# A change to a kernel

A Trainium2 kernel in raw Bass. Each change is traced through the code before it is run; then its result is given, and at the end why.

## The inputs

From the reference program:

~~~python
D_MODEL = 1024
BATCH = 1
SEQ = 512
DEPTH = 1
CHUNK = 64
Q_BLOCK = 128
SB_HEADS = 8
SB_HEAD_DIM = 64
SB_WIDTH = SB_HEADS * SB_HEAD_DIM
RET_HEADS = 4
RET_KEY_DIM = 128
RET_VALUE_DIM = 128
RET_QK_WIDTH = RET_HEADS * RET_KEY_DIM
RET_V_WIDTH = RET_HEADS * RET_VALUE_DIM
D_FF = 4 * D_MODEL
RMS_EPS = 1e-6
GN_EPS = 1e-5
ROPE_BASE = 10000.0
SPLIT_SIZES = (SB_WIDTH, SB_WIDTH, SB_WIDTH,
               RET_QK_WIDTH, RET_QK_WIDTH, RET_V_WIDTH, RET_V_WIDTH,
               D_MODEL, D_MODEL)
SPLIT_POINTS = tuple(int(p) for p in np.cumsum(SPLIT_SIZES)[:-1])
W_IN_COLS = int(sum(SPLIT_SIZES))
kernel_name = "sandwich_macaron_stickbreak_retention_hybrid"
_drawn_inputs = setup_inputs
def setup_inputs(seed: int = 0) -> dict:
    key = jax.random.key(seed)
    ks = jax.random.split(key, 20)
    def dense(k, fan_in, fan_out):
        return jax.random.normal(k, (DEPTH, fan_in, fan_out), jnp.float32) * fan_in ** -0.5
    def gain(k):
        return 1.0 + 0.02 * jax.random.normal(k, (DEPTH, D_MODEL), jnp.float32)
    return {
        "x": jax.random.normal(ks[0], (BATCH, SEQ, D_MODEL), jnp.float32),
        "g_ffn1_pre": gain(ks[1]),
        "g_ffn1_post": gain(ks[2]),
        "w_ffn1_gate": dense(ks[3], D_MODEL, D_FF),
        "w_ffn1_up": dense(ks[4], D_MODEL, D_FF),
        "w_ffn1_down": dense(ks[5], D_FF, D_MODEL),
        "g_mix_pre": gain(ks[6]),
        "w_in": dense(ks[7], D_MODEL, W_IN_COLS),
        "w_proj_sb": dense(ks[8], SB_WIDTH, D_MODEL),
        "w_proj_ret": dense(ks[9], RET_V_WIDTH, D_MODEL),
        "w_out": dense(ks[10], D_MODEL, D_MODEL),
        "g_mix_post": gain(ks[11]),
        "g_ffn2_pre": gain(ks[12]),
        "g_ffn2_post": gain(ks[13]),
        "w_ffn2_gate": dense(ks[14], D_MODEL, D_FF),
        "w_ffn2_up": dense(ks[15], D_MODEL, D_FF),
        "w_ffn2_down": dense(ks[16], D_FF, D_MODEL),
    }
def setup_inputs(seed=0):
    import zlib
    import numpy as np
    out = dict(_drawn_inputs(seed))
    spreads = {}
    factors = {'g_ffn1_pre': 2.904,
     'g_ffn1_post': 4.391,
     'g_mix_post': 11.022,
     'g_ffn2_pre': 19.849,
     'g_ffn2_post': 33.831}
    for name, (base, spread) in spreads.items():
        noise = np.random.default_rng([zlib.crc32(name.encode()), seed]).standard_normal(out[name].shape)
        drawn = base * np.exp(spread * noise) if base else spread * noise
        out[name] = __import__('jax').numpy.asarray(drawn.astype(out[name].dtype))
    for name, factor in factors.items():
        out[name] = (out[name] * factor).astype(out[name].dtype)
    return out
~~~

## The kernel

This version passes the check below. Parts that the changes do not touch are left out, as marked.

~~~python
from contextlib import ExitStack
import numpy as np
import concourse.bass as bass
from concourse import mybir
ALU = mybir.AluOpType
ACT = mybir.ActivationFunctionType
F32 = mybir.dt.float32
F32R = mybir.dt.float32r
P = 128
T = 512
D = 1024
KD = D // P
TT = T // P
# ... lines 14 to 20 left out
UNIT = KD * P
SLOTS = 4
AHEAD = 2
HALF = T // 2
KH = KD // 2
PRODUCTS = 7
NG = NF // 2
PE_ORDER = (1, 2, 6, 7, 5, 4, 3)
SPLIT_ORDER = (1, 2, 7, 6, 5, 4, 3)
DOWN_ORDER = (1, 7, 6, 4, 5, 2, 3)
DOWN_UNITS = 8
CHUNKS = 4
LEFT = 3
PLACE = {7: 0, 5: 1, 4: 2, 3: 3, 1: 4, 2: 5, 6: 6}
RAW11, RAW21, RAW12, RAW22 = range(4)
FIRST_SPLITS = ((RAW11, 0, UNIT), (RAW21, 0, UNIT // 2), (RAW21, UNIT // 2, UNIT // 2), (RAW12, 0, UNIT // 2),
                (RAW12, UNIT // 2, UNIT // 2), (RAW22, 0, UNIT // 2), (RAW22, UNIT // 2, UNIT // 2))
FIRST_FREE = {1: 5, 2: 5, 6: 6}
def made(p, m):
    return p * PRODUCTS + PE_ORDER.index(m) + 1
def splits(p, m):
    return p * PRODUCTS + SPLIT_ORDER.index(m) + 1
U_UP1 = 0
U_DOWN1 = U_UP1 + PRODUCTS * NG
U_V = U_DOWN1 + PRODUCTS * DOWN_UNITS
U_HEADS = U_V + 8
U_MERGE = U_HEADS + 5 * PAIRS
U_OUT = U_MERGE + 4 * KD
U_UP2 = U_OUT + KD
U_DOWN2 = U_UP2 + PRODUCTS * NG
# ... lines 51 to 57 stand in the diff
CONST_BYTES = 2080
LINE = 2048
def constants():
    p = np.arange(P)
# ... lines 62 to 117 left out
    events, at = fill[:lead], lead
# ... lines 119 to 127 left out
        at = upto
# ... lines 129 to 143 left out
def build(nc, x, gains, w_gate1, w_up1, w_down1, w_in, w_proj_sb, w_proj_ret, w_out,
          w_gate2, w_up2, w_down2, const, decay_t, rope_t, x_mid, out):
    with ExitStack() as ctx:
# ... lines 147 to 149 left out
        def place(name, shape, dt=F32, at=None):
            size = -(-int(np.prod(shape[1:])) * 4 // 32) * 32
            off = top[0] if at is None else at
            if at is None:
                top[0] += size
            assert off + size <= ARENA, (name, off + size)
            return nc.alloc_sbuf_tensor_at(name, shape, dt, offset=base + off), off + size
# ... lines 157 to 163 left out
        x_tok, _ = place("x_tok", [P, TT, D])
        h_at = top[0]
        h_hi, _ = place("h_hi", [P, KD, T], F32R)
        h_lo, _ = place("h_lo", [P, KD, T], F32R)
        w_raw, _ = place("w_raw", [P, SLOTS, UNIT])
# ... lines 169 to 177 left out
        act, ea = place("act", [P, 2, 2, NG, HALF], at=act_at)
# ... lines 179 to 183 left out
        assert e == h_at
        a1_hi, e = place("a1_hi", [P, KD, HALF], F32R, at=h_at)
# ... lines 186 to 192 left out
        s3_hi, e = place("s3_hi", [P, KH, HALF], F32R, at=ea)
# ... lines 194 to 197 left out
        m1_c, e = place("m1_c", [P, T], at=e1)
        u2_c, e = place("u2_c", [P, T], at=e)
        assert e <= small_at
# ... lines 201 to 208 stand in the diff
            l_lo.append(place(f"l_lo{i}", [P, CHUNKS, HALF], F32R, at=e + UNIT * 4)[0])
            e += 2 * UNIT * 4
        assert e <= act_at
        d_m1, e = place("d_m1", [P, 2, T], at=ea)
# ... lines 213 to 215 left out
        assert e <= small_at
# ... lines 217 to 220 left out
        b22_hi, e = place("b22_hi", [P, UNIT], F32R, at=e)
        a21_hi, e = place("a21_hi", [P, KH, HALF], F32R, at=act_at + quarter + 4096)
        b22_lo, e = place("b22_lo", [P, UNIT], F32R, at=act_at + quarter + 12288)
# ... lines 224 to 263 left out
        ps = ctx.enter_context(nc.psum_tensor("ps", [P, 8, T], F32))
        def sem(name):
            return ctx.enter_context(nc.semaphore(name))
        raw_full = [sem(f"raw_full{i}") for i in range(SLOTS)]
        w_hi_done, w_lo_done, unit_done = sem("w_hi_done"), sem("w_lo_done"), sem("unit_done")
        ident_in, const_in, tables_in = sem("ident_in"), sem("const_in"), sem("tables_in")
        x_in = [sem(f"x_in{t}") for t in range(TT)]
        g_in = [sem(f"g_in{i}") for i in range(6)]
        y_ready, y_squared, y_std, y_rstd, y_scaled, x_done = (
            sem("y_ready"), sem("y_squared"), sem("y_std"), sem("y_rstd"), sem("y_scaled"), sem("x_done"))
        x_squared, x_std, x_rstd, xn_done, xt_done, h_hi_done, h_lo_done = (
            sem("x_squared"), sem("x_std"), sem("x_rstd"), sem("xn_done"), sem("xt_done"), sem("h_hi_done"),
            sem("h_lo_done"))
        silu_done, a_done = sem("silu_done"), sem("a_done")
        f_sum, l_hi_done, l_lo_done = sem("f_sum"), sem("l_hi_done"), sem("l_lo_done")
        r_load = [sem(f"r_load{q}") for q in range(DOWN_UNITS)]
        r_full = [sem(f"r_full{q}") for q in range(DOWN_UNITS)]
# ... lines 281 to 288 stand in the diff
        t_done, copied, summed = sem("t_done"), sem("copied"), sem("summed")
        x_left = [sem("x_left0"), sem("x_left1")]
        v_ready, v_copied = sem("v_ready"), sem("v_copied")
        q_hi_done, q_lo_done, rope_mul, rope_done, g_copied = (
            sem("q_hi_done"), sem("q_lo_done"), sem("rope_mul"), sem("rope_done"), sem("g_copied"))
        z_ready, l_step, sp_raw, sp_ready, cum_done, s_done = (
            sem("z_ready"), sem("l_step"), sem("sp_raw"), sem("sp_ready"), sem("cum_done"), sem("s_done"))
# ... lines 296 to 302 stand in the diff
            sem("gn_copied"), sem("gn_squared"), sem("gn_var"), sem("gn_std"))
        gate_abs, gate_exp, gate_ln, gate_log, gate_scaled, gate_made = (
            sem("gate_abs"), sem("gate_exp"), sem("gate_ln"), sem("gate_log"), sem("gate_scaled"), sem("gate_made"))
        gn_v, or_hi_done, or_lo_done = sem("gn_v"), sem("or_hi_done"), sem("or_lo_done")
        sig_done, tm_done, m_done, m_hi_done, m_lo_done = (
            sem("sig_done"), sem("tm_done"), sem("m_done"), sem("m_hi_done"), sem("m_lo_done"))
        out_stored = sem("out_stored")
# ... lines 310 to 338 left out
        def unit_cols(u):
            return half_units(u - U_MERGE) if U_MERGE <= u < U_OUT else UNIT
        def bank_pair(t):
            return ps[:, 2 * t:2 * t + 2, :]
        def tok(t):
            return slice(t * P, (t + 1) * P)
# ... lines 345 to 352 left out
        def bank_cols(bank):
            return ps[:, bank, :].rearrange("p (f t) -> p f t", f=2)
        def left_of(m, c):
# ... lines 356 to 362 stand in the diff
            return ps[:, first:first + 3:2, :]
        N_T = 4 * (NG - 1)
        T_ORDER = (7, 6, 4, 5)
# ... lines 366 to 370 left out
        def _(sp_eng):
            def load(u, slot, src, cols=UNIT):
                sp_eng.wait_ge(w_lo_done, u - (SLOTS - 1))
                dst = w_raw[:, slot, 0:cols].rearrange("p (k c) -> p k c", k=src.shape[1])
                sp_eng.dma_start(dst, src).then_inc(raw_full[slot], 16)
# ... lines 376 to 381 left out
            def ffn_loads(fi, u0, wg, wu, wd, x_src):
# ... lines 383 to 387 left out
                def fetch(slot, src, used=None):
                    if used is not None:
                        sp_eng.wait_ge(*used)
                    dst = w_raw[:, slot, :].rearrange("p (k c) -> p k c", k=src.shape[1])
                    sp_eng.dma_start(dst, src).then_inc(raw_full[slot], 16)
# ... lines 393 to 397 left out
                for slot in range(SLOTS):
                    wait(sp_eng, w_lo_done, u0 - SLOTS + slot + 1)
# ... lines 400 to 402 left out
                if fi:
                    for t in range(TT):
                        sp_eng.wait_ge(x_done, TT + t + 1)
                        sp_eng.dma_start(x_mid[tok(t), :], x_tok[:, t, :]).then_inc(x_left[t // 2], 16)
# ... lines 407 to 410 left out
                def down_block(m, q):
                    j, d = m
                    return wd.rearrange("(g j p) c -> p g j c", j=2, p=P)[:, 2 * q:2 * q + 2, j, d * T:(d + 1) * T]
                def sum_load(m, q):
                    dst = d_sum[:, q, :].rearrange("p (g c) -> p g c", g=2)
                    sp_eng.dma_start(dst, down_block(m, q)).then_inc(r_load[q], 16)
                sp_eng.wait_ge(t_done, (fi + 1) * N_T)
                def m1_load(i):
                    dst = d_m1_raw[i][:, :].rearrange("p (g c) -> p g c", g=2)
                    sp_eng.dma_start(dst, down_block((0, 0), SLOTS + i)).then_inc(m1_in[i], 16)
                fetch(RAW11, down_block((0, 0), RAW11))
                fetch(RAW21, down_block((0, 0), RAW21))
                sp_eng.wait_ge(comb_done, 8 * fi + 8)
                m1_load(0)
                sp_eng.wait_ge(unit_done, ud - PRODUCTS + PE_ORDER.index(2) + 1)
                for q in range(4):
                    sum_load((0, 1), q)
                fetch(RAW12, down_block((0, 0), RAW12))
                fetch(RAW22, down_block((0, 0), RAW22), (w_lo_done, ud))
                sp_eng.wait_ge(unit_done, ud - PRODUCTS + PE_ORDER.index(7) + 1)
                m1_load(1)
                m1_load(2)
                sp_eng.wait_ge(unit_done, ud - PRODUCTS + PE_ORDER.index(5) + 1)
                sum_load((0, 1), 4)
                sum_load((0, 1), 5)
                sp_eng.wait_ge(unit_done, ud - PRODUCTS + PE_ORDER.index(4) + 1)
# ... lines 437 to 459 stand in the diff
                    fetch(q % SLOTS, down_block((1, q // DOWN_UNITS), q % DOWN_UNITS), (w_lo_done, u + q - SLOTS + 1))
            def first_tile(t):
                sp_eng.dma_start(x_tok[:, t, :], x[tok(t), :]).then_inc(x_in[t], 16)
# ... lines 463 to 466 left out
            u = U_V
# ... lines 468 to 472 left out
            sp_eng.wait_ge(unit_done, U_V)
            sp_eng.dma_start(decay[:, :, :], decay_t).then_inc(tables_in, 16)
            for t in range(TT):
                sp_eng.wait_ge(x_done, t + 1)
                sp_eng.dma_start(x_mid[tok(t), :], x_tok[:, t, :]).then_inc(x_spilled, 16)
            sp_eng.wait_ge(unit_done, U_V + 6)
# ... lines 479 to 487 left out
            sp_eng.wait_ge(x_spilled, 16 * TT)
            sp_eng.wait_ge(s_done, len(sb_tiles))
            sp_eng.wait_ge(gn_v, 2 * PAIRS)
            for t in range(TT):
                sp_eng.dma_start(x_tok[:, t, :], x_mid[tok(t), :]).then_inc(x_back, 16)
# ... lines 493 to 499 left out
            for t in range(TT - 1):
                sp_eng.wait_ge(x_done, 2 * TT + t + 1)
                sp_eng.dma_start(out[tok(t), :], x_tok[:, t, :]).then_inc(out_stored, 16)
            for half in range(2):
                sp_eng.wait_ge(x_done, 3 * TT + half)
                cs = slice(half * T, (half + 1) * T)
                sp_eng.dma_start(out[tok(TT - 1), cs], x_tok[:, TT - 1, cs]).then_inc(out_stored, 16)
            sp_eng.wait_ge(out_stored, 16 * (TT + 1))
        @block.tensor
        def _(pe):
            def evacuated(f):
                kind, p = FILLS[f]
                if kind in ("q", "k"):
                    pe.wait_ge(q_lo_done, 2 * p + "qk".index(kind) + 1)
# ... lines 514 to 607 left out
            def pair(fi, u0, p, par, second=False):
# ... lines 609 to 633 left out
                pe.wait_ge(w_lo_done, p * PRODUCTS + (n0 + 5))
# ... lines 635 to 638 left out
                pe.wait_ge(w_lo_done, p * PRODUCTS + (n0 + 6))
                pe.wait_ge(copied, p * 3 + (c0 + 3))
                product_of(4, B_DOWN)
                pe.wait_ge(w_lo_done, p * PRODUCTS + (n0 + 7))
# ... lines 643 to 656 left out
            def down_unit(fi, ud, u, tiles=(0, 1), last=False):
# ... lines 658 to 660 left out
                first = m in (1, 7, 6) and q == 0
                for g in range(2):
                    cols = slice(g * T, (g + 1) * T)
                    for tile in tiles:
                        o, at = ps[:, down_banks(m)[tile], :], slice(tile * P, (tile + 1) * P)
                        sh, sl = lh[:, 2 * (q % 2) + g, at], ll[:, 2 * (q % 2) + g, at]
                        pe.matmul(o, sh, wh[:, cols], start=first and g == 0, stop=False, skip_group_check=True)
# ... lines 668 to 670 left out
            def down(fi, u0, between):
                ud = u0 + PRODUCTS * NG
                for n in range(PRODUCTS * CHUNKS):
                    m = DOWN_ORDER[n // CHUNKS]
                    if n % CHUNKS == 0:
# ... lines 676 to 678 left out
                        elif m == 4:
                            pe.wait_ge(d_copied, 2 * fi + 2)
                        elif m == 5:
                            pe.wait_ge(d_summed, 4 * fi + 2)
# ... lines 683 to 689 stand in the diff
                            pe.wait_ge(w_lo_done, ud + u + 1)
                            down_unit(fi, ud, u, last=m in (3, 4) and u % DOWN_UNITS == DOWN_UNITS - 1
                                      ).then_inc(unit_done, 1)
                    else:
                        for tile in range(2):
                            for u in (2 * n, 2 * n + 1):
                                if tile == 0:
                                    pe.wait_ge(w_lo_done, ud + u + 1)
# ... lines 698 to 700 left out
                            if tile == 0:
                                mm.then_inc(y_half, 1)
# ... lines 703 to 719 left out
            def values_sb(t):
                pe.wait_ge(h_lo_done, TT + t + 1)
                for j in range(4):
                    u = U_V + j
                    if t == 0:
                        pe.wait_ge(w_lo_done, u + 1)
# ... lines 726 to 733 left out
            def values_r(j, tiles, last):
                u = U_V + 4 + j
                pe.wait_ge(w_lo_done, u + 1)
# ... lines 737 to 872 left out
            for k in range(KD - LAST):
                pe.wait_ge(w_lo_done, U_OUT + k + 1)
# ... lines 875 to 884 left out
            def last_out(t, halves=(0, 1)):
                if halves == (0, 1):
                    for k in range(KD - LAST, KD):
                        if t == 0:
                            pe.wait_ge(w_lo_done, U_OUT + k + 1)
# ... lines 890 to 914 left out
        def _(act_eng):
            act_eng.dma_start(cst[:, 0:MEAN], const[:, 0:MEAN]).then_inc(ident_in, 16)
            act_eng.preload_act_table_set("sqrt_and_others")
            def split(u, slot, turn, cols=UNIT):
                act_eng.wait_ge(raw_full[slot], turn * 16 + 16)
                wait(act_eng, unit_done, u - (SLOTS - 1))
                act_eng.activation(w_hi[slot][:, 0:cols], w_raw[:, slot, 0:cols], ACT.Copy).then_inc(w_hi_done, 1)
            def split_u(u):
                if u < U_END:
                    split(u, u % SLOTS, raw_turn(u), unit_cols(u))
            def y_spread(n, t, last_unit=None):
# ... lines 926 to 933 stand in the diff
                    act_eng.wait_ge(unit_done, last_unit + 1)
                first = n != 1 and t >= 2
                cs = slice(T if first else 0, D)
                act_eng.activation(JUNK[(1, 2, 1)[n]][:, cs], bank_pair(t).rearrange("p b c -> p (b c)")[:, cs], ACT.Square,
                                   accum_out=ssq[:, t:t + 1]).then_inc(y_squared, 1)
                if first:
                    act_eng.wait_ge(y_first, n + t - 1)
                act_eng.wait_ge(y_squared, TT * n + t + 1)
                act_eng.activation(std[:, t:t + 1], ssq[:, t:t + 1], ACT.Sqrt,
                                   bias=v_sum[:, 1, t:t + 1] if first else cst[:, EPS:EPS + 1], scale=1.0 / D
# ... lines 944 to 959 left out
            def stream_hi(n, t):
# ... lines 961 to 965 left out
                else:
                    act_eng.wait_ge(xn_done, TT * n + 2)
                    if n:
                        act_eng.wait_ge(x_left[0], 32)
                    act_eng.activation(a21_hi[:, :, tok(t - 2)], block_of(n, t, 0), ACT.Copy)
                    act_eng.activation(a22_hi[:, :, tok(t - 2)], block_of(n, t, 1), ACT.Copy).then_inc(h_hi_done, 1)
# ... lines 972 to 975 left out
            def head_hi():
                act_eng.wait_ge(raw_full[RAW11], 16)
# ... lines 978 to 987 left out
            def weights_hi(fi, u0, p, m):
                slot = PLACE[m]
# ... lines 990 to 994 left out
                else:
                    sum_made(fi, p, m)
                    act_eng.activation(w_hi[slot][:, :], w_sum[slot][:, :], ACT.Copy).then_inc(w_hi_done, 1)
            def return_wait(u0, p, m):
                if isinstance(p, int) and p == 1:
                    wait(act_eng, unit_done, u0 + FIRST_FREE.get(m, PLACE[m] + 1 - SLOTS))
                else:
                    act_eng.wait_ge(unit_done, p * PRODUCTS + (u0 + PE_ORDER.index(m) + 1 - PRODUCTS))
            def sum_made(fi, p, m):
                act_eng.wait_ge(t_done, p * 4 + (fi * N_T + T_ORDER.index(m) - 3))
            def first_hi(fi, u0, i):
# ... lines 1006 to 1008 left out
                act_eng.wait_ge(raw_full[raw], raw_turn(u0) * 16 + 16)
# ... lines 1010 to 1027 left out
            def keep_m7(fi, u0, p):
                act_eng.wait_ge(unit_done, p * PRODUCTS + (u0 + 4))
                if isinstance(p, int) and p == 1:
                    act_eng.wait_ge(comb_done, 8 * fi + 8)
                else:
                    act_eng.wait_ge(a_done, p * 2 + (NF * fi - 1))
                act_eng.activation(m7_c[:, :], ps[:, B_DOWN, :], ACT.Copy).then_inc(copied, 1)
# ... lines 1035 to 1038 left out
            def ffn(fi, u0, between):
                ud = u0 + PRODUCTS * NG
                c0 = N_SUMS * fi - 3
                def turn_of(p, par, last=False, first=False):
                    if first:
                        keep_m1(fi, u0, p, par)
                    weights_hi(fi, u0, p, 5)
                    weights_hi(fi, u0, p, 4)
                    if first:
                        keep_u2(fi, u0, p, par)
                    else:
# ... lines 1050 to 1055 stand in the diff
                        keep_u2(fi, u0, p, par)
                    if last:
# ... lines 1058 to 1064 stand in the diff
                        unit_hi(fi, ud, 1)
                    else:
                        weights_hi(fi, u0, p + 1, 7)
                        weights_hi(fi, u0, p + 1, 6)
# ... lines 1069 to 1079 left out
                turn_of(1, 1, first=True)
                with act_eng.Fori(1, NG // 2 - 1) as turn:
# ... lines 1082 to 1086 left out
                for n in range(1, PRODUCTS * CHUNKS):
# ... lines 1088 to 1096 left out
                    if n == 5:
                        act_eng.wait_ge(unit_done, ud + DOWN_UNITS)
                        act_eng.activation(d_m1[:, :, :], bank_two(4), ACT.Copy).then_inc(d_copied, 1)
                    if n == 9:
                        act_eng.wait_ge(unit_done, ud + 2 * DOWN_UNITS)
                        act_eng.activation(d_m7[:, :, :], bank_two(0), ACT.Copy).then_inc(d_copied, 1)
                    between(n)
            def chunk_hi(fi, ud, n):
                ph, c = divmod(n, CHUNKS)
                m = DOWN_ORDER[ph]
                act_eng.wait_ge(unit_done, ud + 2 * (n - LEFT) + 2 if n >= LEFT else ud - PRODUCTS + n + 1)
                if m == 1:
                    act_eng.wait_ge(a_done, NF * fi + 2 * CHUNKS * (c + 1))
                elif m in (7, 6, 5, 3):
                    act_eng.wait_ge(f_sum, 16 * fi + CHUNKS * (7, 6, 5, 3).index(m) + c + 1)
                act_eng.activation(l_hi[n % LEFT][:, :, :], left_of(m, c), ACT.Copy).then_inc(l_hi_done, 1)
            def unit_hi(fi, ud, u):
                ph, q = divmod(u, DOWN_UNITS)
                m = DOWN_ORDER[ph]
                act_eng.wait_ge(unit_done, ud + u - (SLOTS - 1))
                if m == 1 and q >= SLOTS:
# ... lines 1118 to 1124 stand in the diff
                    if m == 5:
                        act_eng.wait_ge(t1_made, DOWN_UNITS * fi + q + 1)
                        src = t1_at(q)
                    else:
                        act_eng.wait_ge(r_full[q], 48 * fi + 16 * ph)
                        src = d_sum[:, q, :]
                act_eng.activation(w_hi[u % SLOTS][:, :], src, ACT.Copy).then_inc(w_hi_done, 1)
            def negate(ud, q):
                act_eng.wait_ge(w_lo_done, ud + DOWN_ORDER.index(7) * DOWN_UNITS + q + 1)
                act_eng.activation(d_sum[:, q, :], d_sum[:, q, :], ACT.Copy, scale=-1.0).then_inc(r_neg, 1)
# ... lines 1135 to 1150 left out
            def first_channels(n):
                act_eng.wait_ge(unit_done, (U_V if n == 0 else U_END) - DOWN_UNITS)
# ... lines 1153 to 1175 left out
            def split_v(j):
                act_eng.wait_ge(raw_full[j % SLOTS], raw_turn(U_V + j) * 16 + 16)
# ... lines 1178 to 1339 left out
        def _(dve):
# ... lines 1341 to 1430 left out
            def weights_lo(fi, u0, p, m):
                slot = PLACE[m]
# ... lines 1433 to 1470 left out
            def sum_t4(fi, u0, p):
                dve.wait_ge(t_done, p * 4 + (fi * N_T - 2))
                free(u0, p, 4)
                dve.wait_ge(raw_full[RAW21], p * 16 + (raw_turn(u0) * 16 + 16))
                dve.tensor_tensor(w_sum[PLACE[4]][:, :], w_raw[:, RAW21, :],
                                  w_sum[PLACE[6]][:, :], ALU.subtract).then_inc(t_done, 1)
            def gate_first(u0, p, copies):
                dve.wait_ge(copied, copies)
                dve.wait_ge(unit_done, p * PRODUCTS + (u0 + PE_ORDER.index(2) + 1))
                dve.tensor_tensor(m1_c[:, :], m1_c[:, :], ps[:, B_M2, :], ALU.add).then_inc(summed, 1)
            def up_second(u0, p, par, copies):
                dve.wait_ge(copied, copies)
                dve.wait_ge(unit_done, p * PRODUCTS + (u0 + PE_ORDER.index(5) + 1))
                dve.tensor_tensor(m7_c[:, :], m7_c[:, :], ps[:, B_UP[par], :], ALU.add).then_inc(summed, 1)
            def gate_second(u0, p):
                dve.wait_ge(unit_done, p * PRODUCTS + (u0 + PE_ORDER.index(4) + 1))
                dve.tensor_tensor(u2_c[:, :], u2_c[:, :], ps[:, B_DOWN, :], ALU.add).then_inc(summed, 1)
# ... lines 1488 to 1492 left out
            def gated_first(u0, p, par, silus):
                a = act[:, :, 0, p, :]
                dve.wait_ge(silu_done, silus)
                dve.wait_ge(unit_done, p * PRODUCTS + (u0 + PE_ORDER.index(3) + 1))
# ... lines 1497 to 1502 left out
            def ffn(fi, u0, between):
                ud = u0 + PRODUCTS * NG
                c0, s0 = N_SUMS * fi - 3, 2 * NG * fi
                def turn_of(p, par, last=False, first=False):
# ... lines 1507 to 1509 left out
                    if first:
                        gate_first(u0, p, p * 3 + (c0 + 1))
                    weights_lo(fi, u0, p, 4)
                    if first:
# ... lines 1514 to 1521 left out
                    if last:
                        chunk_lo(fi, 0)
                        unit_lo(ud, 0)
# ... lines 1525 to 1535 stand in the diff
                        sum_t1(fi, u0, p + 1)
                    gated_second(p, p * 2 + (s0 + 2), p * 3 + (c0 + 2))
                    gated_first(u0, p, par, p * 2 + (s0 + 1))
# ... lines 1539 to 1551 left out
                turn_of(1, 1, first=True)
                with dve.Fori(1, NG // 2 - 1) as turn:
                    i = turn * 2
# ... lines 1555 to 1558 left out
                for n in range(PRODUCTS * CHUNKS):
# ... lines 1560 to 1562 left out
                        unit_lo(ud, 2 * n)
                        unit_lo(ud, 2 * n + 1)
                    if n < 3 * CHUNKS:
# ... lines 1566 to 1573 stand in the diff
                    if n == 13:
                        dve.wait_ge(unit_done, ud + 3 * DOWN_UNITS)
                        dve.tensor_tensor(d_u2[:, :, :], d_m1[:, :, :], bank_two(5), ALU.add).then_inc(d_summed, 1)
                    if n == 17:
                        dve.wait_ge(unit_done, ud + 4 * DOWN_UNITS)
                        dve.wait_ge(d_summed, 4 * fi + 2)
                        dve.tensor_tensor(bank_two(0), d_u2[:, :, :], bank_two(0), ALU.add).then_inc(d_summed, 1)
                    if n == 21:
                        dve.wait_ge(unit_done, ud + 5 * DOWN_UNITS)
# ... lines 1583 to 1588 stand in the diff
                dve.wait_ge(l_hi_done, PRODUCTS * CHUNKS * fi + n + 1)
                dve.tensor_tensor(l_lo[n % LEFT][:, :, :], left_of(DOWN_ORDER[ph], c),
                                  l_hi[n % LEFT][:, :, :].bitcast(F32), ALU.subtract).then_inc(l_lo_done, 1)
            def unit_lo(ud, u):
                ph, q = divmod(u, DOWN_UNITS)
                src = d_sum[:, q, :]
                if DOWN_ORDER[ph] == 1 and q >= SLOTS:
                    src = d_m1_raw[q - SLOTS][:, :]
                elif DOWN_ORDER[ph] in (1, 2, 3):
                    src = w_raw[:, q % SLOTS, :]
                elif DOWN_ORDER[ph] == 5:
                    src = t1_at(q)
                dve.wait_ge(w_hi_done, ud + u + 1)
# ... lines 1602 to 1617 stand in the diff
                split_before = PRODUCTS * CHUNKS * fi
                wait(dve, f_sum, 16 * fi + n + 1 - CHUNKS if step else 0)
                if step == 0:
                    dve.wait_ge(a_done, NF * fi + 2 * CHUNKS * (c + 1))
                    dve.tensor_tensor(a21, a21, a11, ALU.subtract).then_inc(f_sum, 1)
                elif step == 1:
                    dve.wait_ge(l_lo_done, split_before + CHUNKS + c + 1)
                    dve.tensor_tensor(a21, a21, a22, ALU.subtract).then_inc(f_sum, 1)
                elif step == 2:
                    dve.wait_ge(l_lo_done, split_before + c + 1)
                    dve.tensor_tensor(a11, a21, a11, ALU.add).then_inc(f_sum, 1)
# ... lines 1629 to 1644 stand in the diff
                    dve.wait_ge(g_in[G_PRE_MIX], 16)
                    into_stream(0, 1, G_POST1, 0.5)
                    normalise(1, 0, G_PRE_MIX)
                if n == 24:
                    normalise(1, 1, G_PRE_MIX)
                if n == 27:
                    stream_lo(1, 0)
                    stream_lo(1, 1)
                    first_half(0, 2, G_POST1)
# ... lines 1654 to 1660 stand in the diff
                    into_stream(2, 1, G_POST2, 0.5)
                if n == 27:
                    first_half(2, 2, G_POST2)
                    first_half(2, 3, G_POST2)
# ... lines 1665 to 1683 left out
            def split_v(j):
                dve.wait_ge(w_hi_done, U_V + j + 1)
                dve.tensor_tensor(w_lo[v_slot(j)][:, :], w_raw[:, j % SLOTS, :], w_hi[v_slot(j)][:, :].bitcast(F32),
# ... lines 1687 to 1696 stand in the diff
            into_stream(0, 3, G_POST1, 0.5)
            split_v(5)
            normalise(1, 3, G_PRE_MIX)
# ... lines 1700 to 1706 left out
            split_u(U_V + 6)
            split_u(U_V + 7)
            split_u(U_HEADS)
            split_u(U_HEADS + 1)
            def centre_v(t):
                if t < TT - 1:
                    dve.wait_ge(v_ready, TT - 1 + t + 1)
                else:
                    dve.wait_ge(unit_done, U_V + 8)
                vals = ps[:, 2 * t + 1, :].rearrange("p (h c) -> p h c", c=RD)
                dve.tensor_reduce(v_sum[:, t, :], vals, axis=mybir.AxisListType.X, op=ALU.add).then_inc(v_summed, 1)
                dve.wait_ge(v_summed, t + 1)
                dve.scalar_tensor_tensor(out=v_r[:, t, :].rearrange("p (h c) -> p h c", c=RD),
                                         in0=v_sum[:, t, :].unsqueeze(2).broadcast_to([P, RH, RD]), scalar=-1.0 / RD,
                                         in1=vals, op0=ALU.mult, op1=ALU.add).then_inc(v_centred, 1)
# ... lines 1722 to 1725 left out
            for ev in chain_first(events):
# ... lines 1727 to 1794 left out
                elif ev[0] == "gn_e":
# ... lines 1796 to 1798 left out
                    dve.scalar_tensor_tensor(out=gate, in0=g_r[:, :], scalar=0.0, in1=gate, op0=ALU.min,
                                             op1=ALU.subtract).then_inc(gate_log, 1)
# ... lines 1801 to 1804 left out
                    dve.scalar_tensor_tensor(out=gn_t[:, :], in0=gn_t[:, :], scalar=-0.5, in1=gate, op0=ALU.mult,
                                             op1=ALU.add).then_inc(gate_scaled, 1)
# ... lines 1807 to 1816 left out
            def merge(d, par, waits, first=0):
# ... lines 1818 to 1829 left out
                dve.tensor_tensor(tm[:, par, 0, :], tm[:, par, 0, :], tm[:, par, 1, :], ALU.add).then_inc(m_done, 1)
                dve.wait_ge(m_hi_done, d + 1)
                dve.tensor_tensor(m_lo[:, d, :], tm[:, par, 0, :], m_hi[:, d, :].bitcast(F32), ALU.subtract
                                  ).then_inc(m_lo_done, 1)
            merge(0, 0, False, first=2)
            merge(1, 1, False)
            with dve.Fori(1, KD // 2) as turn:
                d = turn * 2
                for par in range(2):
                    merge(d + par, par, True)
            for k in range(AHEAD, KD):
                split_u(U_OUT + k)
# ... lines 1842 to 1848 stand in the diff
            into_stream(1, 1, G_POST_MIX, 1.0)
            normalise(2, 1, G_PRE2)
            into_stream(1, 2, G_POST_MIX, 1.0)
# ... lines 1852 to 1855 left out
            normalise(2, 3, G_PRE2)
            stream_lo(2, 2)
            stream_lo(2, 3)
# ... lines 1859 to 1866 stand in the diff
        def _(pool):
            def weight_sums(fi, ud, wd):
# ... lines 1869 to 1875 stand in the diff
                            pool.wait_ge(w_lo_done, ud + DOWN_ORDER.index(6) * DOWN_UNITS + q + 1)
                        src = wd.rearrange("(g j p) c -> p g j c", j=2, p=P)[:, 2 * q:2 * q + 2, j, d * T:(d + 1) * T]
                        pool.dma_start(d_sum[:, q, :].rearrange("p (g c) -> p g c", g=2), src, accum_op=ALU.add
                                       ).then_inc(r_full[q], 16)
            weight_sums(0, U_DOWN1, w_down1)
            nl = nw = 0
            for ev in events:
                if ev[0] == "z" and ev[1][1] == 0:
# ... lines 1884 to 1889 left out
                    for hh in range(2 if b > 0 else 0):
                        pool.wait_ge(sp_ready, nl + hh + 1)
                        wait(pool, cum_lo_done, cum_count(nl + hh - 2))
                        first = cum[:, hh, (b - 1) * P:b * P]
                        if b == TT - 1:
                            pool.tensor_copy(first, sp[:, hh, 0:P]).then_inc(cum_done, 1)
                        else:
                            pool.tensor_copy(first, sp[:, hh, 0:P])
                            pool.tensor_tensor(cum[:, hh, b * P:T - P], cum[:, hh, b * P:T - P],
                                               sp[:, hh, P:T - b * P], ALU.add).then_inc(cum_done, 1)
# ... lines 1900 to 1930 left out
~~~

## The check

Each version is built for the chip and then run in the instruction-level simulator with its race detector on. The run must end, and the outputs must be finite and agree with the reference within bounds. A version can fail by a data race, a semaphore race, a deadlock, NaN or inf, wrong values, a read of memory that it has not written, or a refusal by the build. The simulator fills memory that was never written with NaN and refuses most reads of bytes that still belong to an earlier tile. The race detector takes semaphore waits and drains, with what follows from them, as order. Queue order serves between TensorE's matmuls and transposes, except in the row-tile case below; on another engine it does not order a compute instruction's write after an earlier compute instruction's read, whatever the distance. It also counts as data races, when nothing orders them, two engines on one PSUM bank and 32-partition quadrant, reads included; two matmuls from different row tiles of one tiling mode into one bank and quadrant; and two Pool instructions in which different Q7 cores both read or both write the same 16 partitions, the cores being counted from each operand's start partition. A wait on an engine's compute instruction covers its earlier compute instructions. Most reads of SBUF or PSUM bytes last written under another tensor's name are refused, padding included.

## Change 1, to the kernel above

~~~diff
--- before.py
+++ after.py
@@ -51,7 +51,7 @@
 U_END = U_DOWN2 + PRODUCTS * DOWN_UNITS
 def raw_turn(u):
     return (u // SLOTS - (PRODUCTS - SLOTS) * NG // SLOTS * ((u >= U_DOWN1) + (u >= U_DOWN2))
-            - 5 * ((u >= U_V) + (u >= U_END)))
+            - 9 * ((u >= U_V) + (u >= U_END)))
 C_QSB, C_KSB, C_VSB, C_QR, C_KR, C_VR, C_GR, C_GATE_SB, C_GATE_RET = 0, 4, 8, 12, 16, 20, 24, 28, 36
 IDENT, EPS, MEAN, NEG_TRI, NEG_ONES = 0, 128, 130, 258, 386
 CONST_COLS = 514
@@ -201,8 +201,8 @@
         d_sum, e = place("d_sum", [P, DOWN_UNITS, UNIT], at=h_at)
         d_m1_raw = [place(f"d_m1_raw{i}", [P, UNIT], at=at)[0] for i, at in
                     enumerate((ea + 3 * UNIT * 4, ea, ea + UNIT * 4, 0))]
-        d_t1, e = place("d_t1", [P, DOWN_UNITS // 2, UNIT], at=0)
-        assert e <= h_at
+        d_t1 = [place(f"d_t1_{q}", [P, UNIT], at=at)[0] for q, at in
+                ((4, ea + 3 * UNIT * 4), (5, 2 * UNIT * 4), (6, 3 * UNIT * 4), (7, ea + 4 * UNIT * 4))]
         l_hi, l_lo, e = [], [], mix_at
         for i in range(LEFT):
             l_hi.append(place(f"l_hi{i}", [P, CHUNKS, HALF], F32R, at=e)[0])
@@ -281,8 +281,8 @@
         y_squared_first, y_first = sem("y_squared_first"), sem("y_first")
         m1_in = [sem(f"m1_in{i}") for i in range(SLOTS)]
         t1_made = sem("t1_made")
-        r_neg, d_copied, d_summed, y_half, y_whole = (
-            sem("r_neg"), sem("d_copied"), sem("d_summed"), sem("y_half"), sem("y_whole"))
+        r_neg, d_copied, d_summed, y_half, m1_added = (
+            sem("r_neg"), sem("d_copied"), sem("d_summed"), sem("y_half"), sem("m1_added"))
         xn_first, xt_first, hi_first, lo_first, w_head_hi, w_head_lo = (
             sem("xn_first"), sem("xt_first"), sem("hi_first"), sem("lo_first"), sem("w_head_hi"), sem("w_head_lo"))
         a1_kept, comb_done, s_hi_done, s_lo_done = sem("a1_kept"), sem("comb_done"), sem("s_hi_done"), sem("s_lo_done")
@@ -296,7 +296,7 @@
         w_raw_done, w_masked, w_ret, o_done = sem("w_raw_done"), sem("w_masked"), sem("w_ret"), sem("o_done")
         osb_hi_done, osb_lo_done = sem("osb_hi_done"), sem("osb_lo_done")
         v_summed, v_centred = sem("v_summed"), sem("v_centred")
-        x_spilled, x_back, tri_done = sem("x_spilled"), sem("x_back"), sem("tri_done")
+        x_spilled, x_early, x_back, tri_done = sem("x_spilled"), sem("x_early"), sem("x_back"), sem("tri_done")
         sp_hi_done, sp_lo_done, cum_hi_done, cum_lo_done = (
             sem("sp_hi_done"), sem("sp_lo_done"), sem("cum_hi_done"), sem("cum_lo_done"))
         gn_copied, gn_squared, gn_var, gn_std = (
@@ -356,7 +356,9 @@
             j, half = {1: (0, 1), 7: (0, 0), 6: (0, 0), 4: (1, 0), 5: (0, 1), 2: (1, 1), 3: (0, 0)}[m]
             return act[:, j, half, c * CHUNKS:(c + 1) * CHUNKS, :]
         def t1_at(q):
-            return d_t1[:, q, :] if q < DOWN_UNITS // 2 else d_sum[:, q - DOWN_UNITS // 2, :]
+            return w_raw[:, q, :] if q < SLOTS else d_t1[q - SLOTS][:, :]
+        def b11_at(q):
+            return w_raw[:, q, :] if q < SLOTS else d_m1_raw[q - SLOTS][:, :]
         def down_banks(m):
             return {1: (4, 6), 2: (4, 6), 6: (5, 7), 5: (5, 7), 3: (5, 7), 7: (0, 2), 4: (0, 2)}[m]
         def bank_two(first):
@@ -437,23 +439,23 @@
                 m1_load(3)
                 sum_load((0, 1), 6)
                 sum_load((0, 1), 7)
-                for q in range(DOWN_UNITS):
-                    used = (w_lo_done, ud + 2 * DOWN_UNITS) if q < 2 else (t1_made, DOWN_UNITS * fi + q - 1)
-                    fetch(2 * (q % 2), down_block((0, 1), q), used)
-                    fetch(2 * (q % 2) + 1, down_block((0, 0), q))
-                for q in range(SLOTS):
-                    fetch(q, down_block((1, 0), q), (t1_made, DOWN_UNITS * fi + 7 + q // 2))
+                if fi:
+                    sp_eng.wait_ge(x_left[0], 32)
+                    sp_eng.wait_ge(x_left[1], 32)
+                sp_eng.wait_ge(w_lo_done, ud + DOWN_UNITS)
+                for t in (0, 1):
+                    sp_eng.dma_start(x_tok[:, t, :], x_src[tok(t), :]).then_inc(x_early, 16)
                 sp_eng.wait_ge(l_lo_done, (fi * PRODUCTS + DOWN_ORDER.index(4) + 1) * CHUNKS)
                 if fi == 0:
                     gain(G_POST1)
                     gain(G_PRE_MIX)
                 else:
                     gain(G_POST2)
-                sp_eng.wait_ge(w_lo_done, ud + DOWN_ORDER.index(5) * DOWN_UNITS + DOWN_UNITS // 2)
-                if fi:
-                    sp_eng.wait_ge(x_left[0], 32)
-                    sp_eng.wait_ge(x_left[1], 32)
-                for t in range(TT):
+                t1_used = ud + DOWN_ORDER.index(5) * DOWN_UNITS
+                for q in range(SLOTS):
+                    fetch(q, down_block((1, 0), q), (w_lo_done, t1_used + q + 1))
+                sp_eng.wait_ge(w_lo_done, t1_used + DOWN_UNITS - 1)
+                for t in (2, 3):
                     sp_eng.dma_start(x_tok[:, t, :], x_src[tok(t), :]).then_inc(x_back, 16)
                 u = ud + DOWN_ORDER.index(2) * DOWN_UNITS
                 for q in range(SLOTS, 2 * DOWN_UNITS):
@@ -683,7 +685,7 @@
                         elif m == 2:
                             pe.wait_ge(d_copied, 2 * fi + 1)
                         elif m == 3:
-                            pe.wait_ge(d_summed, 4 * fi + 4)
+                            pe.wait_ge(m1_added, fi + 1)
                     pe.wait_ge(l_lo_done, PRODUCTS * CHUNKS * fi + n + 1)
                     if n < PRODUCTS * CHUNKS - 1:
                         for u in (2 * n, 2 * n + 1):
@@ -926,8 +928,10 @@
                 if n != 1:
                     if t < 2:
                         act_eng.wait_ge(d_summed, 4 * (n // 2) + 4)
+                    elif t == 2:
+                        act_eng.wait_ge(y_half, n // 2 + 1)
                     else:
-                        act_eng.wait_ge(y_whole, 2 * (n // 2) + t - 1)
+                        act_eng.wait_ge(unit_done, U_V if n == 0 else U_END)
                 elif t < TT - 1:
                     act_eng.wait_ge(y_ready, t + 1)
                 else:
@@ -1050,6 +1054,8 @@
                         keep_m1(fi, u0, p, par)
                     weights_hi(fi, u0, p, 3)
                     silu(p, p * 3 + (c0 + 1), False)
+                    if first:
+                        keep_m7(fi, u0, p)
                     if not last:
                         weights_hi(fi, u0, p + 1, 1)
                     if not first:
@@ -1058,7 +1064,8 @@
                         chunk_hi(fi, ud, 0)
                     else:
                         weights_hi(fi, u0, p + 1, 2)
-                    keep_m7(fi, u0, p)
+                    if not first:
+                        keep_m7(fi, u0, p)
                     if last:
                         unit_hi(fi, ud, 0)
                         chunk_hi(fi, ud, 1)
@@ -1118,7 +1125,7 @@
                     act_eng.wait_ge(m1_in[q - SLOTS], 16 * fi + 16)
                     src = d_m1_raw[q - SLOTS][:, :]
                 elif m in (1, 2, 3):
-                    turn = raw_turn(ud) + {1: 0, 2: 5, 3: 7}[m] + q // SLOTS
+                    turn = raw_turn(ud) + {1: 0, 2: 1, 3: 3}[m] + q // SLOTS
                     act_eng.wait_ge(raw_full[q % SLOTS], turn * 16 + 16)
                     src = w_raw[:, q % SLOTS, :]
                 else:
@@ -1525,11 +1532,13 @@
                     up_second(u0, p, par, p * 3 + (c0 + 3))
                     if last:
                         unit_lo(ud, 1)
+                        sum_t1_down(fi, ud, 0)
                     else:
                         sum_t2(fi, u0, p + 1)
                     gate_second(u0, p)
                     if last:
                         chunk_lo(fi, 1)
+                        sum_t1_down(fi, ud, 1)
                     else:
                         weights_lo(fi, u0, p + 1, 7)
                         sum_t4(fi, u0, p + 1)
@@ -1566,8 +1575,9 @@
                         down_sum(fi, n)
                     elif 18 <= n < 18 + CHUNKS:
                         down_sum(fi, n - 18 + 3 * CHUNKS)
-                    if 11 <= n < 11 + DOWN_UNITS:
-                        sum_t1_down(fi, ud, n - 11)
+                    if 1 <= n < CHUNKS:
+                        sum_t1_down(fi, ud, 2 * n)
+                        sum_t1_down(fi, ud, 2 * n + 1)
                     if n == 9:
                         dve.wait_ge(d_copied, 2 * fi + 2)
                         dve.tensor_tensor(d_m7[:, :, :], d_m7[:, :, :], d_m1[:, :, :], ALU.add).then_inc(d_summed, 1)
@@ -1583,6 +1593,9 @@
                         dve.wait_ge(d_summed, 4 * fi + 3)
                         dve.tensor_tensor(ps[:, 1, :], d_m7[:, 0, :], ps[:, 5, :], ALU.add)
                         dve.tensor_tensor(ps[:, 3, :], d_m7[:, 1, :], ps[:, 7, :], ALU.add).then_inc(d_summed, 1)
+                        dve.wait_ge(d_copied, 2 * fi + 1)
+                        dve.tensor_tensor(ps[:, 5, :], d_m1[:, 0, :], ps[:, 5, :], ALU.add)
+                        dve.tensor_tensor(ps[:, 7, :], d_m1[:, 1, :], ps[:, 7, :], ALU.add).then_inc(m1_added, 1)
                     between(n)
             def chunk_lo(fi, n):
                 ph, c = divmod(n, CHUNKS)
@@ -1602,16 +1615,11 @@
                 dve.tensor_tensor(w_lo[u % SLOTS][:, :], src, w_hi[u % SLOTS][:, :].bitcast(F32), ALU.subtract
                                   ).then_inc(w_lo_done, 1)
             def sum_t1_down(fi, ud, q):
-                turn = raw_turn(ud) + 1 + q // 2
-                slot = 2 * (q % 2)
-                dve.wait_ge(raw_full[slot], turn * 16 + 16)
-                dve.wait_ge(raw_full[slot + 1], turn * 16 + 16)
-                if q < DOWN_UNITS // 2:
+                dve.wait_ge(r_load[q], 16 * fi + 16)
+                dve.wait_ge(w_lo_done, ud + q + 1)
+                if q in (5, 6):
                     dve.wait_ge(unit_done, ud)
-                else:
-                    dve.wait_ge(w_lo_done, ud + DOWN_ORDER.index(4) * DOWN_UNITS + q - DOWN_UNITS // 2 + 1)
-                dve.tensor_tensor(t1_at(q), w_raw[:, slot, :], w_raw[:, slot + 1, :], ALU.subtract
-                                  ).then_inc(t1_made, 1)
+                dve.tensor_tensor(t1_at(q), d_sum[:, q, :], b11_at(q), ALU.subtract).then_inc(t1_made, 1)
             def down_sum(fi, n):
                 step, c = divmod(n, CHUNKS)
                 a21, a11, a22, a12 = left_of(7, c), left_of(1, c), left_of(4, c), left_of(2, c)
@@ -1629,16 +1637,9 @@
                 else:
                     dve.wait_ge(l_lo_done, split_before + 2 * CHUNKS + c + 1)
                     dve.tensor_tensor(a21, a12, a21, ALU.add).then_inc(f_sum, 1)
-            def last_sum(fi, ud, tile):
-                if tile == 0:
-                    dve.wait_ge(y_half, fi + 1)
-                else:
-                    dve.wait_ge(unit_done, ud + PRODUCTS * DOWN_UNITS)
-                b = ps[:, down_banks(3)[tile], :]
-                dve.tensor_tensor(b, d_m1[:, tile, :], b, ALU.add).then_inc(y_whole, 1)
             def first_norms(n):
                 if n == 22:
-                    dve.wait_ge(x_back, 16 * TT)
+                    dve.wait_ge(x_early, 32)
                     dve.wait_ge(g_in[G_POST1], 16)
                     into_stream(0, 0, G_POST1, 0.5)
                 if n == 23:
@@ -1654,7 +1655,7 @@
                     first_half(0, 3, G_POST1)
             def first_outputs(n):
                 if n == 22:
-                    dve.wait_ge(x_back, 16 * 3 * TT)
+                    dve.wait_ge(x_early, 64)
                     dve.wait_ge(g_in[G_POST2], 16)
                     into_stream(2, 0, G_POST2, 0.5)
                 if n == 23:
@@ -1687,10 +1688,9 @@
                                   ALU.subtract).then_inc(w_lo_done, 1)
             split_u(U_V)
             split_u(U_V + 1)
-            last_sum(0, U_DOWN1, 0)
             split_u(U_V + 2)
-            last_sum(0, U_DOWN1, 1)
             split_u(U_V + 3)
+            dve.wait_ge(x_back, 32)
             into_stream(0, 2, G_POST1, 0.5)
             split_v(4)
             normalise(1, 2, G_PRE_MIX)
@@ -1842,7 +1842,7 @@
             for i in range(PRODUCTS):
                 first_lo(U_UP2, i)
             dve.wait_ge(g_in[G_POST_MIX], 16)
-            dve.wait_ge(x_back, 16 * 2 * TT)
+            dve.wait_ge(x_back, 32 + 16 * TT)
             into_stream(1, 0, G_POST_MIX, 1.0)
             dve.wait_ge(g_in[G_PRE2], 16)
             normalise(2, 0, G_PRE2)
@@ -1859,8 +1859,7 @@
             stream_sums(2, 2)
             stream_sums(2, 3)
             ffn(1, U_UP2, first_outputs)
-            last_sum(1, U_DOWN2, 0)
-            last_sum(1, U_DOWN2, 1)
+            dve.wait_ge(x_back, 64 + 16 * TT)
             into_stream(2, 2, G_POST2, 0.5)
             into_stream(2, 3, G_POST2, 0.5, halves=2)
         @block.gpsimd
@@ -1869,7 +1868,7 @@
                 for step, (j, d) in enumerate(((1, 1), (0, 0), (1, 0))):
                     for q in range(DOWN_UNITS):
                         if step == 0:
-                            pool.wait_ge(r_load[q], 16 * fi + 16)
+                            pool.wait_ge(t1_made, DOWN_UNITS * fi + q + 1)
                         elif step == 1:
                             pool.wait_ge(r_neg, DOWN_UNITS * fi + q + 1)
                         else:
~~~

### Trace

1. The hunks, in order.
- `raw_turn`: offset 5 becomes 9; `raw_full` turns.
- `d_t1`: four tensors at `ea`+12288, 8192, 12288, `ea`+16384.
- `y_whole` is replaced by `m1_added`.
- `x_early` is added.
- `t1_at` returns `w_raw[:, q]` for q<4, else `d_t1`; `b11_at` is new.
- SP: 16 fetches go; `x_tok` tiles 0,1 reload early on `x_early`, tiles 2,3 later on `x_back`; the first four fetches for product 2 move.
- PE: product 3 waits on `m1_added`.
- `y_spread`: t=2 waits on `y_half`, t=3 on `unit_done`.
- Two hunks move `keep_m7` earlier in the first turn.
- `unit_hi`: turns {0,1,3}.
- DVE last turn: `sum_t1_down` 0 and 1.
- DVE loop: `sum_t1_down` 2..7 at n=1..3.
- n=21: `d_m1` is added into banks 5 and 7.
- `sum_t1_down`: new waits and operands.
- `last_sum` and its three call-site hunks go; waits on `x_early` and `x_back` are recounted.
- Pool step 0 waits on `t1_made`.

2. Do the `raw_full` turns agree? The removed loop gave each slot 4 loads, so 5+4=9. Each slot now gets one load for product 1, two for product 2 and two for product 3: turns 0, 1-2, 3-4, five in all. The 56 units give 56/4=14 and 14-5=9. The constant and the table {0,1,3} match.

3. Addresses. UNIT*4 = 4096 bytes, and each `x_tok` tile is 4096 bytes. The start of `top` is left out. The removed `d_t1` lay at 0 with 16384 bytes and `assert e <= h_at`, and `x_tok` is the 16384 bytes just below `h_at`. The new code guards tiles 2,3 against `d_t1_5` (8192) and `d_t1_6` (12288). That puts tile t at 4096*t. `d_m1_raw3` is at 0, on tile 0. `d_m1_raw1` shares `ea` with `d_m1`. What lay at `ea`+16384 is left out.

4. `sum_t1_down`, q=0, 1 (ud=112 for fi=0, with NG=16 from CHUNKS*CHUNKS chunks of `act`). It waits for `r_load[q]` at 16 and `w_lo_done` at 113, 114. It writes `w_raw[:, q]` in place. ScalarE's read in `unit_hi` is covered through `w_hi_done`, which `unit_lo` awaited, and `unit_lo`'s own read by the wait on `w_lo_done`. Can it hang? Of the last pair's products `r_load[0..3]` need only product 2, which precedes `up_second`'s wait on product 5. All operands are SBUF fp32 from partition 0, which is legal on VectorE.

5. q=4: it reads `d_m1_raw0` and writes the same bytes as `d_t1_4` in one instruction. Later readers use `t1_at(4)`, the name last written. q=5: it reads `d_m1_raw1` at n=2. ScalarE overwrites `ea` with `d_m1` after `unit_done` 120, which needs `w_lo_done` 120 from `unit_lo(7)` at n=3, a later VectorE instruction. That closes it. q=6: `d_m1_raw2` at `ea`+4096 is read at n=3. The place of `d_m7` is left out; its write waits for `unit_done` 128, which follows `unit_lo(15)` at n=7.

6. q=7 against the early reload. At n=3 VectorE runs, among others, `unit_lo(ud, 6)`, `unit_lo(ud, 7)`, `down_sum`, `sum_t1_down(6)`, `sum_t1_down(7)`. `unit_lo(7)` raises `w_lo_done` to ud+8=120. SP has `sp_eng.wait_ge(w_lo_done, ud + DOWN_UNITS)`, also 120, and then starts the DMA into `x_tok[:, 0, :]`, bytes 0..4095. `sum_t1_down(7)` waits for the same 120 and then reads `b11_at(7)` = `d_m1_raw[3]`, bytes 0..4095. Does any other SP wait cover that read? The earlier ones are `t_done`, `comb_done`, `w_lo_done` at ud, `unit_done` of the last pair, and `x_left` for fi=1; all precede it. `t1_made` 8 would mark the read, and the removed SP lines were the ones that waited on `t1_made`. Nor does VectorE wait on `x_early` before n=22. The DMA write and the VectorE read are unordered on every schedule: a data race in the first FFN.

7. The other SP moves. `t1_used` = 112+4*8 = 144. Fetch q waits for 145..148, the `unit_lo` that reads `t1_at(q)` in `w_raw`, so slot q is free. Tiles 2,3 wait for 151, the `unit_lo` of q=6, which covers q=5 as well. These hold.

8. Pool step 0 accumulates into `d_sum[:, q]` after `t1_made` 8fi+q+1. Increments come in the order q=0..7, and each follows the wait on `r_load[q]` and the read of `d_sum`. Is there a cycle? `unit_hi(8)` needs `r_full[0]`, which needs `t1_made` 1 from the last turn. `unit_lo(8)` sits at n=4, after all eight sums. No cycle shows in the printed lines.

9. n=21 on VectorE. The first instruction reads `ps[:, 5, :]` into bank 1, and the second reads bank 7 and raises `d_summed` to 4fi+4. The added pair writes banks 5 and 7. The only wait between them is `d_copied` 2fi+1, a ScalarE count reached at n=5. Queue order does not order a write after an earlier read on VectorE, and nothing waits for `d_summed` 4fi+4 here. This is a second unordered pair, later than step 6.

10. Values of that move. Product 3 has `start` false, and products 6 and 5 wrote those banks on all 128 partitions. The Trainium skill, "PSUM — Partial Sum Buffer", states that VectorE writes leave the written-bits alone and that a matmul without the first flag adds where the bit is set. So product 3 adds onto `d_m1` + bank, the sum that `last_sum` formed. `m1_added` fi+1 keeps TensorE off banks 5 and 7 until both writes end.

11. Removed `last_sum` waits: `y_half` and `unit_done` ud+56. ScalarE now holds both: t=2 reads banks 4,5 after `y_half` while TensorE writes bank 7, and t=3 reads banks 6,7 after U_V = 168. `into_stream`, and thus its waits, is left out.

12. Counts. `x_early` reaches 32 and then 64, each a full total of two DMAs. `x_back` reaches 32, then 32+64=96, then 128 = 64+16*TT. All three waits match.

13. `keep_m7` in the first turn still comes third, so `copied` counts m1, u2, m7 as before. It waits for product 7 of pair 1, whose weights were split earlier, and for `comb_done`, whose producer is left out.

14. Weighing. No build refusal shows: one semaphore more, 4096 bytes at `ea`+16384. No hang shows. Two unordered pairs are certain. First comes the reload of `x_tok` tile 0 against the read of `d_m1_raw3` at n=3 of the first FFN; if the DMA landed first, a refusal for another tensor's name is possible instead. Second comes the write after read on banks 5 and 7 at n=21. The forecast is a data race.

Verdict before the run: it fails with a data race (chance of passing: 4 in 100).

### Result

The version failed with a data race.

~~~text
RaceCondition: Single-core race (core 0)
READ(d_m1_raw3_105) without proper synchronization with prior op WRITE(x_tok_55) that updates x_early to 16, but this READ only waited on x_early >= 0. The prior op is SDMA packets on HWDGE queue of SP (qSPDynamicHW) engines 0,1,2,3,4,5,6,7,8,9,10,11,12,13,14,15 (#85 on engine 0).
Prior Instruction I-227 :  SP DMACopy wait:S[w_lo_done]>=120 out=[dt.float32@x_tok_55_set:[[4096, 128], [1, 1024]]] in=[dt.float32@x_set:[[1024, 128], [1, 1024]]] queue=qSPDynamicHW mode=Copy oob_is_err=True cce_op=AluOpType.bypass single_packet=False ant_dge_precooked=True  update:S[x_early]+=16
Current Instruction I-8206 : DVE TensorTensor wait:S[w_lo_done]>=120 out=[dt.float32@d_t1_7_109_set:[[1024, 128], [1, 1024]]] in=[dt.float32@d_sum_101_set+7168:[[8192, 128], [1, 1024]], dt.float32@d_m1_raw3_105_set:[[1024, 128], [1, 1024]]] op=AluOpType.subtract  update:S[t1_made]++1
~~~

## Trying a fix

Step 6 found this pair: I-227 writes x_tok_55 after w_lo_done 120, and I-8206 reads d_m1_raw3_105. The early reload needs t1_made at 8 per FFN. Step 9's bank 5 and 7 write gets a wait for d_summed 4*fi+4 first.

~~~diff
--- before.py
+++ after.py
@@ -443,5 +443,5 @@
                     sp_eng.wait_ge(x_left[0], 32)
                     sp_eng.wait_ge(x_left[1], 32)
-                sp_eng.wait_ge(w_lo_done, ud + DOWN_UNITS)
+                sp_eng.wait_ge(t1_made, DOWN_UNITS * (fi + 1))
                 for t in (0, 1):
                     sp_eng.dma_start(x_tok[:, t, :], x_src[tok(t), :]).then_inc(x_early, 16)
@@ -1595,4 +1595,5 @@
                         dve.tensor_tensor(ps[:, 3, :], d_m7[:, 1, :], ps[:, 7, :], ALU.add).then_inc(d_summed, 1)
                         dve.wait_ge(d_copied, 2 * fi + 1)
+                        dve.wait_ge(d_summed, 4 * fi + 4)
                         dve.tensor_tensor(ps[:, 5, :], d_m1[:, 0, :], ps[:, 5, :], ALU.add)
                         dve.tensor_tensor(ps[:, 7, :], d_m1[:, 1, :], ps[:, 7, :], ALU.add).then_inc(m1_added, 1)
~~~

The eighth t1_made increment of each FFN comes from sum_t1_down(7), after unit_lo(7), so it covers both reads of d_m1_raw3. All its loads are issued before the new SP wait, so no cycle shows. The d_summed wait follows its own producer on VectorE and covers both bank reads. The left-out tenant of ea+16384 and the left-out stream code could still hide a fault, but a pass is more likely. Chance of passing: 84 in 100.

The patched version passed the check.

The run confirms that the patched version, not run on a chip, passes. The `t1_made` wait cures the reload race: it holds the reload until the last read of `d_m1_raw[3]` is done. The try speaks of "both reads" and means VectorE's two; ScalarE's read in `unit_hi` is a third, and it is covered through the `w_hi_done` wait in `unit_lo`. No run shows that the `d_summed` wait was needed. Queue order on VectorE does not order that write after the earlier read.

## Why change 1 failed

The check's rule decides it: semaphore waits and drains, with what follows from them, are order. Before the change the reload waited for `w_lo_done` 112+32+4 = 148, after every VectorE read of `d_m1_raw[3]`. A chip would be exposed too (not run): the Trainium skill, "Trainium Architecture — The Big Picture", calls unsynchronised concurrent access to one memory a real hazard, and early x values would corrupt `d_t1_7`.

The trace in hindsight. The forecast of a data race was right, and step 6 decided it. Step 3 inferred the tile addresses with the start of `top` left out, and the message bears out the overlap. The second pair, of steps 9 and 14, is not borne out: the failing run names only the first pair. The message also settles step 14's doubt: a race, not a refusal over a tensor's name. Steps 5, 11 and 13 rested on left-out lines; the patched version's pass shows no checker fault there. Two details that did not bear on the verdict are wrong. Step 1 counts three call-site hunks of `last_sum`, but the diff removes four calls in two hunks. Step 11 has t=2 read banks 4,5 and t=3 read banks 6,7, but with `cs = slice(T if first else 0, D)` the printed Square in `y_spread` reads only bank 5 and only bank 7.

To carry over. When a change adds a later reader to a buffer whose bytes a DMA refills under another name, check that the DMA is ordered after that last reader, by a wait on the reader's increment or on one that follows from it. If the DMA and the reader wait only on the same semaphore value, that value does not order them.
